# A change to a kernel

A Trainium2 kernel in raw Bass. Each change is traced through the code before it is run; then its result is given, and at the end why.

## The inputs

From the reference program:

~~~python
D_MODEL = 1024
BATCH = 1
SEQ = 256
DEPTH = 1
MEM_LEN = 256
HEAD_DIM = 64
MIX_WIDTH = D_MODEL
DA_WIDTH = MIX_WIDTH // 2
SB_WIDTH = MIX_WIDTH - DA_WIDTH
DA_HEADS = DA_WIDTH // (2 * HEAD_DIM)
DA_V = 2 * HEAD_DIM
SB_HEADS = SB_WIDTH // HEAD_DIM
DA_Q_COLS = DA_HEADS * 2 * HEAD_DIM
DA_K_COLS = DA_HEADS * 2 * HEAD_DIM
DA_V_COLS = DA_HEADS * DA_V
SB_COLS = SB_HEADS * HEAD_DIM
IN_COLS = DA_Q_COLS + DA_K_COLS + DA_V_COLS + 3 * SB_COLS
ROT_DIM = HEAD_DIM // 4
ROPE_THETA = 500000.0
X_HEADS = 4
X_HEAD_DIM = D_MODEL // X_HEADS
D_FF = 4 * D_MODEL
Q_BLOCK = 128
EPS = 1e-6
ROPE_THETA_2 = 10000.0
NORM_EPS = 1e-6
NEG = -1e30
NSA_HEADS = 12
NSA_KV_GROUPS = 3
NSA_HPG = NSA_HEADS // NSA_KV_GROUPS
CMP_BLOCK = 32
CMP_STRIDE = 16
CMP_HIDDEN = 256
SLC_BLOCK = 64
SLC_TOPK = 16
WIN_SIZE = 512
SLC_Q_BLOCK = 64
WIN_Q_BLOCK = 128
DIL_PAIRS = ((128, 1), (512, 4), (2048, 16))
DIL_GROUPS = len(DIL_PAIRS)
DIL_HPG = 4
DIL_HEADS = DIL_GROUPS * DIL_HPG
def setup_inputs(seed=0):
    out = dict(first_inputs(seed))
    for name, value in second_inputs(seed + 1).items():
        if name != "x":
            out[name + "_2"] = value
    return out
def setup_inputs(seed=0):
    import zlib
    import numpy as np
    out = dict(_drawn_inputs(seed))
    spreads = {}
    factors = {'lambda_k1': 3.127,
     'lambda_q2': 3.306,
     'g_subln': 4.834,
     'g_cross': 8.0,
     'g_mem': 8.0,
     'g_mlp': 3.211,
     'norm1_g_2': 7.557,
     'q_norm_a_2': 8.0,
     'k_norm_cmp_2': 8.0,
     'k_norm_slc_2': 8.0,
     'k_norm_win_2': 8.0,
     'cmp_k_pos_2': 5.913,
     'q_norm_b_2': 8.0,
     'k_norm_b_2': 8.0,
     'norm2_g_2': 8.825,
     'cmp_v_pos_2': 6.064}
    for name, (base, spread) in spreads.items():
        noise = np.random.default_rng([zlib.crc32(name.encode()), seed]).standard_normal(out[name].shape)
        drawn = base * np.exp(spread * noise) if base else spread * noise
        out[name] = __import__('jax').numpy.asarray(drawn.astype(out[name].dtype))
    for name, factor in factors.items():
        out[name] = (out[name] * factor).astype(out[name].dtype)
    return out
~~~

## The kernel

This version passes the check below. Parts that the changes do not touch are left out, as marked.

~~~python
import math
from contextlib import ExitStack
import numpy as np
import concourse.bass as bass
from concourse import mybir
D = 1024
S = 256
P = 128
NT = S // P
KT = D // P
HD = 64
EPS = 1e-6
# ... lines 13 to 16 left out
QA, KC, VC, KS, VS, KW, VW, GA, QB, KB, VB, GM = (
# ... lines 18 to 58 left out
def build(nc, a, out):
# ... lines 60 to 62 left out
    with ctx:
        def sb(name, shape, dt=f32):
            return ctx.enter_context(nc.sbuf_tensor(name, shape, dt))
        def sem(name):
            return ctx.enter_context(nc.semaphore(name))
# ... lines 68 to 79 left out
        AR = sb("arena", [P, 16712])
# ... lines 81 to 87 left out
        def bank(b, n=1):
            return PS[:, 512 * b:512 * (b + n)]
# ... lines 90 to 109 left out
        u2 = AR[:, 0:2 * GM].rearrange("p (t c) -> p t c", t=NT)
# ... lines 111 to 123 left out
        hg = u2[:, :, 1024:2048]
# ... lines 125 to 132 left out
        r45 = rstd_n[:, 10:12]
# ... lines 134 to 159 left out
        smax = small(24)
        cden = small(24)
        dl = [small(24) for _ in range(4)]
        d8 = [small(8) for _ in range(3)]
        cwork = gbuf[0][:, :]
        hx, hu = cwork[:, 0:192], cwork[:, 192:384]
        kva, ksq = cwork[0:15, 0:192], cwork[0:15, 192:384]
        kcd = gbuf[1][0:15, 512:896]
        kcT1, kcT2 = cwork[0:15, 384:448], cwork[0:15, 448:512]
        kvb = cwork[0:15, 800:992]
        kcB = cwork[:, 576:672]
        hrow = cwork[:, 768:1024]
        pcT = [cwork[:, 0:512], cwork[:, 672:928]]
        scb = gbuf[1][:, 512:872]
        raw_loaded = [sem(f"raw_loaded{i}") for i in range(3)]
        x_loaded, mem_loaded, cst_loaded = sem("x_loaded"), sem("mem_loaded"), sem("cst_loaded")
        msk_loaded, misc_loaded = sem("msk_loaded"), sem("misc_loaded")
        gain_loaded = [sem(f"gain_loaded{i}") for i in range(7)]
        out_stored = sem("out_stored")
        hi_done = sem("hi_done")
        lo_done = sem("lo_done")
        lo_first = sem("lo_first")
        hi_first = sem("hi_first")
        raw_part, gT_loaded, memT_loaded = [sem(f"raw_part{i}") for i in range(3)], sem("gT_loaded"), sem("memT_loaded")
        lam_loaded = sem("lam_loaded")
        xT_loaded = [sem("xT_loaded0"), sem("xT_loaded1")]
        split_hi, split_lo = sem("split_hi"), sem("split_lo")
        w1_loaded = sem("w1_loaded")
        raw_used = sem("raw_used")
        idle_ready = sem("idle_ready")
        hg_ready, hg_var, h_scaled = sem("hg_ready"), sem("hg_var"), sem("h_scaled")
# ... lines 191 to 196 stand in the diff
        xn_ready = sem("xn_ready")
        norm_sq = sem("norm_sq")
        norm_used = sem("norm_used")
        src_ready = sem("src_ready")
        masks_ready = sem("masks_ready")
        rope_arg = sem("rope_arg")
        rope_sin = sem("rope_sin")
        lam_arg, lam_exp = sem("lam_arg"), sem("lam_exp")
        qk_ready = sem("qk_ready")
        sc_done = sem("sc_done")
        mx_done = sem("mx_done")
        diff_done = sem("diff_done")
        ex_done = sem("ex_done")
        tr_done = sem("tr_done")
        pt_done = sem("pt_done")
        xden_done, xscale_done, xo_hi = sem("xden_done"), sem("xscale_done"), sem("xo_hi")
        pv_done = sem("pv_done")
        post_done = sem("post_done")
        sub_sq, sub_y0 = sem("sub_sq"), sem("sub_y0")
        ya_ready, ya_done, ya_hi, ya_lo = sem("ya_ready"), sem("ya_done"), sem("ya_hi"), sem("ya_lo")
        sb_hi, sb_lo = sem("sb_hi"), sem("sb_lo")
        z_done, z_ln = sem("z_done"), sem("z_ln")
        tri_ready, z_hi, z_lo = sem("tri_ready"), sem("z_hi"), sem("z_lo")
        z_sp, z_cum, z_at, z_pv = sem("z_sp"), sem("z_cum"), sem("z_at"), sem("z_pv")
        up_evac = sem("up_evac")
        sq_ready = sem("sq_ready")
        a_hi, a_lo = sem("a_hi"), sem("a_lo")
        hn_sq, hn_ss, hn_y0, hn_done = sem("hn_sq"), sem("hn_ss"), sem("hn_y0"), sem("hn_done")
        at_ready, ge_arg, ge_sig, hid_ready = (sem("at_ready"), sem("ge_arg"), sem("ge_sig"),
                                               sem("hid_ready"))
        kc_sq, kc_ss, kc_y0, kc_ready = sem("kc_sq"), sem("kc_ss"), sem("kc_y0"), sem("kc_ready")
# ... lines 228 to 241 left out
        strips, halves = [], []
        def col_strip(w, c0, width, mode, x):
            src = w[0].rearrange("(k p) n -> p k n", p=P)
            strips.append(dict(mode=mode, w=width, x=x))
            for q in range(2):
                halves.append((src[:, 4 * q:4 * q + 4, c0:c0 + width], 4 * width, len(strips) - 1))
        def row_strip(parts, x, k0, first=False, last=False, mode="acc"):
            strips.append(dict(mode=mode, w=D, x=x, k0=k0, first=first, last=last))
            for w, r0 in parts:
                src = w[0, r0:r0 + 2 * P, :].rearrange("(k p) n -> p k n", p=P)
                halves.append((src, 2048, len(strips) - 1))
        def mlp_strips(up, down, x, ax):
            def u(j):
                col_strip(up, 512 * j, 512, "up", x)
                strips[-1]["j"] = j
            def d(j):
                row_strip([(down, 512 * j), (down, 512 * j + 256)], ax, 4 * (j % 2), j == 0, j == 7, "down")
                strips[-1]["j"] = j
# ... lines 260 to 264 left out
        for c, mode in enumerate(("tok", "tok", "tok", "T", "T", "tok")):
            col_strip(a["w_in"], 512 * c, 512, mode, 0)
        for c in range(4):
            col_strip(a["w_xkv"], 512 * c, 512, "T" if c < 2 else "tok", 1)
# ... lines 269 to 274 left out
        MLP1 = len(strips)
        mlp_strips(a["w_up"], a["w_down"], 1, 0)
        IN2 = len(strips)
        for c in range(9):
            if c == 5:
                RAW_W1 = len(halves)
                halves.append((a["cmp_k_w1_2"][0].rearrange("(k p) n -> p k n", p=P)[:, 0:8, :], 2048, None))
            col_strip(a["w_in_2"], 512 * c, min(512, GM - 512 * c), "tok", 1)
        for c in range(4):
            col_strip(a["w_in_2"], GM + 512 * c, 512, "tok", 1)
        row_strip([(a["w_o_a_2"], 0), (a["w_o_a_2"], 256)], 0, 0, True, False)
        row_strip([(a["w_o_a_2"], 512), (a["w_o_b_2"], 0)], 0, 4, False, True, "mixed")
        for c in range(2):
            row_strip([(a["w_out_2"], 512 * c), (a["w_out_2"], 512 * c + 256)], 1, 4 * c, c == 0, c == 1)
        MLP2 = len(strips)
        mlp_strips(a["w_up_2"], a["w_down_2"], 0, 1)
        NS = len(strips)
        def pieces(s, q, size):
            return [(0, size // 2), (size // 2, size)] if q == 0 or s < 2 else [(0, size)]
        HI_COUNT = {}
        for s in range(NS):
            for q in range(2):
                for i in range(len(pieces(s, q, 2))):
                    HI_COUNT[s, q, i] = len(HI_COUNT)
        def los(n):
            return n - 1 - (n >= RAW_W1)
        LO_SHARED = {(1, 0): 5, (2, 0): 6, (2, 1): 7}
        W1_PARTS = [(kT.rearrange("p (k n) -> p k n", n=256), "cmp_k_w1_2", 8, 6),
                    (gbuf[1][:, 512:1024].rearrange("p (k n) -> p k n", n=256), "cmp_k_w1_2", 14, 2),
                    (u2[:, 0, 2560:4096].rearrange("p (k n) -> p k n", n=256), "cmp_v_w1_2", 0, 6),
                    (u2[:, 1, 2560:4096].rearrange("p (k n) -> p k n", n=256), "cmp_v_w1_2", 6, 6),
                    (AR[:, 16200:16712].rearrange("p (k n) -> p k n", n=256), "cmp_v_w1_2", 12, 2),
                    (xn[:, 1, 512:1024].rearrange("p (k n) -> p k n", n=256), "cmp_v_w1_2", 14, 2)]
        half_of = {}
        for n, (_, _, s) in enumerate(halves):
# ... lines 310 to 316 stand in the diff
                turn += 1
                banks = [d["pair"], d["pair"] + 1]
            elif d["mode"] == "up":
                continue
# ... lines 321 to 327 stand in the diff
                    pair_user[b] = evacs
        HALVED = [s for s, d in enumerate(strips) if s and not d.get("last")]
        def weights_free(eng, s, part):
            if part == 0 and s in HALVED:
                eng.wait_ge(half_done, HALVED.index(s) + 1)
            else:
                eng.wait_ge(strip_done, s + 1)
        BANKED = [s for s, d in enumerate(strips) if d.get("last")]
        GAIN_OF = {11: 2, 15: 3, IN2 + 16: 6}
        def yb_bank(b):
            return 4 + b
        def tb_at(n):
            return 4 + (n - TB_Y2 if n >= TB_Y2 else n) % 4
        MLP_TURNS = FF // 512 // 2 - 1
        def up_strip(base, j):
            return base + (0 if j == 0 else 2 * j - 1)
        def down_strip(base, j):
            return base + (15 if j == 7 else 2 * j + 2)
        units = []
        for t, hs in [(0, (0, 1)), (0, (2, 3)), (1, (0,)), (1, (1,)), (1, (2,)), (1, (3,))]:
            w = P * (t + 1)
            segs = []
            for c in range(2):
                for hh in hs:
                    r = slice(64 * c, 64 * c + 64)
                    segs.append(dict(
                        row=64 * c, qk=[(qaT[r, 256 * hh + P * t:256 * hh + P * t + P], kaT[r, 256 * hh:256 * hh + w])],
                        v=[u_va[:, k, P * hh:P * hh + P] for k in range(t + 1)], vw=P))
            units.append(dict(kind="diff", t=t, hs=hs, w=w, segs=segs, pr=pr1, mask=(w - P, maskb(C_CAUS, P))))
        U_X = len(units)
        for hh in range(4):
# ... lines 359 to 362 left out
        for t in range(NT):
            w = P * (t + 1)
            n = 4 if t == 0 else 2
            for u in range(12 // n):
                hs = tuple(range(n * u, n * u + n, 2)) + tuple(range(n * u + 1, n * u + n, 2))
                segs = []
                for hh in hs:
                    r = slice(64 * (hh % 2), 64 * (hh % 2) + 64)
                    g = hh // 4
                    segs.append(dict(
                        row=r.start, qk=[(qbT[r, 256 * (hh // 2) + P * t:256 * (hh // 2) + P * t + P],
                             kbT[r, 256 * (hh // 2):256 * (hh // 2) + w])],
                        v=[u2[:, k, VB + 64 * hh:VB + 64 * hh + 64] for k in range(t + 1)], vw=64))
# ... lines 376 to 378 left out
        for t in range(NT):
            w = P * (t + 1)
            for u, branches in [(u, (0, 1)) for u in range(6)] if t == 0 else [(u, (b,)) for u in range(6) for b in range(2)]:
                hs = (2 * u, 2 * u + 1)
                segs = []
                for hh in hs:
                    r = slice(64 * (hh % 2), 64 * (hh % 2) + 64)
                    g = hh // 4
                    for b in branches:
                        vcol, kc = (VS, VW)[b], 768 * b + 256 * g
                        segs.append(dict(
                            row=r.start, qk=[(qT[r, 256 * (hh // 2) + P * t:256 * (hh // 2) + P * t + P], kT[r, kc:kc + w])],
                            v=[u2[:, k, vcol + 64 * g:vcol + 64 * g + 64] for k in range(t + 1)], vw=64))
# ... lines 392 to 433 left out
        def _(sp):
# ... lines 435 to 449 left out
            for n, (src, size, s) in enumerate(halves):
# ... lines 451 to 462 left out
                if n >= 3:
                    if n in (3, 4):
                        sp.wait_ge(lo_first, 2 * (n - 2))
                    elif n - 3 == RAW_W1:
# ... lines 467 to 499 left out
        def _(pool):
# ... lines 501 to 520 left out
            for s in range(NS):
# ... lines 522 to 524 left out
                if s == IN2 + 13:
                    pool.wait_ge(dl_weights, 1)
                    for t in range(NT):
                        o = u2[:, t, 512:1280].rearrange("p (s c) -> p s c", c=64)
# ... lines 529 to 532 left out
                        G.tensor_tensor(u2[:, t, 512:768], u2[:, t, 512:768], u2[:, t, 768:1024],
                                        ALU.add).then_inc(pool_step, 1)
                        pool.wait_ge(pool_step, 2 * t + 2)
                        G.tensor_tensor(xn[:, t, 768:1024], u2[:, t, 512:768], u2[:, t, 1024:1280],
# ... lines 537 to 554 left out
        def _(act):
# ... lines 556 to 560 left out
            def norm_stats(i, src):
# ... lines 562 to 566 left out
                link(nc.scalar.activation(nr_n[:, c], ss_n[:, c], ACT.Ln, scale=1.0 / D, bias=eps))
                nc.scalar.activation(y0_n[:, c], nr_n[:, c], ACT.Exp, scale=-0.5).then_inc(norm_sq, 1)
            strip_n = [0]
            def hi(s, part=None):
                assert s == strip_n[0]
                strip_n[0] += part != 0
                for q, n in enumerate(half_of[s]):
                    if part is not None and q != part:
                        continue
                    if s >= 2:
                        weights_free(act, s - 2, q)
                    for i, (c0, c1) in enumerate(pieces(s, q, halves[n][1])):
                        if i == 0 and n == 2:
                            act.wait_ge(raw_part[2], 16)
                        else:
                            raw_wait(act, n)
                        nc.scalar.activation(HI[s % 2][:, 2048 * q + c0:2048 * q + c1], RAW[n % 3][:, c0:c1],
                                             ACT.Copy).then_inc(hi_done, 1)
            tb = [0]
            fill = [0]
            def fill_hi(b0=0, b1=4):
                buf, done = FILLS[fill[0]]
                act.wait_ge(strip_done, done)
                for b in range(b0, b1):
# ... lines 591 to 594 left out
                    nc.scalar.activation(dst[:, :, P * t:P * t + P], src, ACT.Copy).then_inc(tb_hi, 1)
# ... lines 596 to 623 left out
            def split(buf, src, k0):
                for k in range(k0, k0 + 4):
                    c = slice(S * k, S * k + S)
                    nc.scalar.activation(XH[buf][:, c], src[:, c], ACT.Copy,
                                         scale=gT[:, KT * buf + k:KT * buf + k + 1]).then_inc(split_hi, 1)
# ... lines 629 to 631 left out
            def first_hi(n, i):
# ... lines 633 to 636 left out
                nc.scalar.activation(HI[0][:, 2048 * n + 1024 * i:2048 * n + 1024 * i + 1024],
                                     RAW[n][:, 1024 * i:1024 * i + 1024], ACT.Copy).then_inc(hi_done, 1)
# ... lines 639 to 669 left out
            def sb_to_hi(half):
                act.wait_ge(z_pv, 2 * half + 2)
                nc.scalar.activation(sb_cols(XH, half), bank(2), ACT.Copy).then_inc(sb_hi, 1)
            def ya_to_hi(t):
                act.wait_ge(ya_done, t + 1)
                nc.scalar.activation(ya_cols(XH, t), ya_tile, ACT.Copy, scale=gsub).then_inc(ya_hi, 1)
            hi(9)
            for half in range(2):
# ... lines 678 to 687 left out
                for j in js:
                    link(nc.scalar.activation(sbz[j % 2], sbz[j % 2], ACT.Exp, scale=-1.0))
                for j in js:
                    nc.scalar.activation(sbz[j % 2], sbz[j % 2], ACT.Ln, bias=1.0).then_inc(z_ln, 1)
                if half == 0:
                    act.wait_ge(sub_sq, 1)
                    link(nc.scalar.activation(y0_s, ss_s, ACT.Ln, scale=1.0 / P, bias=eps))
                if half == 0:
                    for j in js:
                        act.wait_ge(z_sp, j + 1)
                        nc.scalar.activation(XH[0][:, 768 * j:768 * j + 768], sbz[j], ACT.Copy).then_inc(z_hi, 1)
                    nc.scalar.activation(y0_s, y0_s, ACT.Exp, scale=-0.5).then_inc(sub_y0, 1)
# ... lines 700 to 721 left out
            def cross_scale(n):
                act.wait_ge(xden_done, n - U_X + 1)
                for t in range(NT):
                    p = pr1[n % 2][:, 256 * t:256 * t + 256]
                    x = nc.scalar.activation(p, p, ACT.Copy, scale=den[:, 4 * n + t:4 * n + t + 1])
                x.then_inc(xscale_done, 1)
            def cross_hi(n):
                act.wait_ge(pv_done, n + 1)
                nc.scalar.activation(cross_out(XH, n), bank(7), ACT.Copy).then_inc(xo_hi, 1)
# ... lines 731 to 749 left out
            def mlp(base, a0, abuf, before):
                for i in range(2, 16):
                    hi(base + i)
                    for j in range(8):
                        if up_strip(0, j) == i - 2:
                            act.wait_ge(sq_ready, a0 + j + 1)
                            act.wait_ge(strip_done, down_strip(base, j - 2) + 1 if j >= 2 else before)
                            c = slice(1024 * (j % 2), 1024 * (j % 2) + 1024)
                            nc.scalar.activation(XH[abuf][:, c], act_q, ACT.Copy).then_inc(a_hi, 1)
            mlp(MLP1, 0, 0, MLP1)
            def squares(i, src, t):
                link(nc.scalar.activation(sq_junk, src[:, t, :], ACT.Square,
                                          accum_out=ss_n[:, 2 * i + t:2 * i + t + 1]))
            hi(IN2)
            fill_hi_between(IN2 + 1)
            act.wait_ge(src_ready, 3)
            squares(4, h, 0)
            squares(4, h, 1)
            hi(IN2 + 2, 0)
            act.wait_ge(hg_ready, 3)
            squares(5, hg, 0)
            act.wait_ge(hg_ready, 4)
            squares(5, hg, 1)
            nc.scalar.activation(lams[:, 0:1], ss_n[:, 11:12], ACT.Copy).then_inc(norm_sq, 1)
            act.wait_ge(hg_var, 2)
            link(nc.scalar.activation(nr_n[:, 8:12], t_nr1[:, 0:4], ACT.Ln))
            nc.scalar.activation(y0_n[:, 8:12], nr_n[:, 8:12], ACT.Exp, scale=-0.5).then_inc(norm_sq, 1)
            hi(IN2 + 2, 1)
            hi(IN2 + 3, 0)
            act.wait_ge(hg_var, 3)
            for t in range(NT):
                nc.scalar.activation(h[:, t, :], hg[:, t, :], ACT.Copy,
                                     scale=rstd_n[:, 8 + t:9 + t]).then_inc(h_scaled, 1)
            def head_squares(i, col, heads):
                c = 384 * (i == 2)
                v = sqb[:, c:c + 128 * heads].rearrange("p (t c) -> p t c", t=NT)
                if i:
                    act.wait_ge(hn_done, 1 if i == 2 else i)
                nc.scalar.activation(v, u2[:, :, col:col + 64 * heads], ACT.Square).then_inc(hn_sq, 1)
            def head_roots(i, heads, n=1):
                act.wait_ge(hn_ss, i + 1)
# ... lines 791 to 796 stand in the diff
            head_roots(0, 12)
            hi(IN2 + 4)
            act.wait_ge(evac_done, strips[IN2 + 3]["evac"])
            head_squares(1, KS, 3)
            head_squares(2, KW, 3)
            hi(IN2 + 5, 0)
            head_roots(2, 6, 2)
            hi(IN2 + 5, 1)
            hi(IN2 + 6)
            nc.scalar.activation(sgn.rearrange("p (t c) -> p t c", t=NT), u2[:, :, GA:GA + 36],
                                 ACT.Sigmoid).then_inc(sg_sig, 1)
            act.wait_ge(ge_arg, 1)
            nc.scalar.activation(hu, hu, ACT.Sigmoid, scale=2.0 * math.sqrt(2.0 / math.pi)).then_inc(ge_sig, 1)
            act.wait_ge(tb_done, TB_W2)
            act.wait_ge(hid_ready, 1)
            nc.scalar.activation(ksq, bank(4 + (TB_W2 - 1) % 4)[0:15, 0:192], ACT.Square).then_inc(kc_sq, 1)
            act.wait_ge(kc_ss, 1)
            link(nc.scalar.activation(y0_h[0:15, 0:3], ss_h[0:15, 0:3], ACT.Ln, scale=1.0 / HD, bias=eps[0:15, :]))
            nc.scalar.activation(y0_h[0:15, 0:3], y0_h[0:15, 0:3], ACT.Exp, scale=-0.5).then_inc(kc_y0, 1)
            hi(IN2 + 7)
            act.wait_ge(evac_done, strips[IN2 + 5]["evac"])
# ... lines 818 to 829 stand in the diff
                exps(n)
                if n - U_A in (1, 2):
                    hi(IN2 + 12, n - U_A - 1)
                if n - U_A in (14, 15):
                    hi(IN2 + 13, n - U_A - 14)
                if n == U_N + 2:
                    act.wait_ge(dl_den, 1)
                    nc.scalar.activation(dl[0], dil_den, ACT.Ln).then_inc(dl_ln, 1)
                if n == U_N + 4:
                    act.wait_ge(dl_arg, 1)
                    nc.scalar.activation(dl[1], dl[1], ACT.Exp).then_inc(dl_exp, 1)
            tb[0] = TB_Y2
            fill_hi()
            hi(IN2 + 14)
            act.wait_ge(gates_in, 4)
            for c, w in ((QB, 1536), (QA, 512)):
                nc.scalar.activation(u2[:, :, c:c + w], u2[:, :, c:c + w], ACT.Sigmoid).then_inc(gates_sig, 1)
            hi(IN2 + 15)
            fill_hi_between(IN2 + 16)
            hi(MLP2)
            fill_hi_between(MLP2 + 1, lambda: row_stats(6, h, 4))
            mlp(MLP2, 8, 1, MLP2)
        @block.vector
        def _(dve):
            chain = [0]
            V = nc.vector
            marked = [0]
            bcasts = [0]
            def link(ins):
                chain[0] += 1
                ins.then_inc(dve_step, 1)
# ... lines 861 to 902 left out
            def fill_lo_block(b):
                buf, done = FILLS[fill[0]]
                dve.wait_ge(strip_done, done)
# ... lines 906 to 922 left out
            def evac(s, dst, scale=None, rows=None, rb=False, rB=rB):
                d = strips[s]
                dve.wait_ge(strip_done, s + 1)
                src = bank(d["pair"], 2)
                if d["mode"] == "tok":
                    src = src.rearrange("p (t c) -> p t c", t=NT)[:, :, 0:d["w"]]
                if rows is not None:
                    V.tensor_tensor(dst, src, bc(rows.unsqueeze(2), [P, NT, d["w"]]), ALU.mult).then_inc(evac_done, 1)
                elif rb:
                    V.scalar_tensor_tensor(dst.rearrange("p (c u) -> p c u", u=S),
                                           src.rearrange("p (c u) -> p c u", u=S), scale,
                                           bc(rB.unsqueeze(1), [P, 4, S]), ALU.mult, ALU.mult).then_inc(evac_done, 1)
                elif scale is None:
                    V.tensor_copy(dst, src).then_inc(evac_done, 1)
                else:
                    V.tensor_scalar(dst, src, scale, None, ALU.mult).then_inc(evac_done, 1)
                dve.wait_ge(evac_done, d["evac"])
            def bank_wait(r, b):
                if b < 3:
                    dve.wait_ge(bank_done, 3 * r + b + 1)
                else:
                    dve.wait_ge(strip_done, BANKED[r] + 1)
# ... lines 945 to 947 left out
            def residual(s, gain):
# ... lines 949 to 962 left out
                if gain is not None:
                    signal(evac_done, 1)
# ... lines 965 to 1022 left out
            evac(0, u_qa, rows=rstd_n[:, 0:2])
            lo_part(2, 0, 1)
            evac(1, u_ka, rows=rstd_n[:, 0:2])
# ... lines 1026 to 1041 left out
            evac(2, u_va, rows=rstd_n[:, 0:2])
# ... lines 1043 to 1050 left out
            evac(3, qsT, 0.125, rb=True)
            for x, dst, scale in ((0, qaT, 0.125), (1, kaT, 1.0)):
                for b in range(2):
                    tb_take(lambda src: V.tensor_scalar(dst[:, 512 * b:512 * b + 512], src, scale, None, ALU.mult))
# ... lines 1055 to 1059 left out
            evac(4, ksT, 1.0, rb=True)
# ... lines 1061 to 1063 left out
            evac(5, u_vs, rows=rstd_n[:, 0:2])
# ... lines 1065 to 1104 left out
            def early_diff(i):
                if i == 2:
                    evac(6, kmT[:, 0:1024], 1.0, rb=True, rB=rBm)
            def hook_diff(i):
                if i == 7:
                    evac(7, kmT[:, 1024:2048], 1.0, rb=True, rB=rBm)
# ... lines 1111 to 1134 left out
            for half in range(2):
# ... lines 1136 to 1150 left out
                evac(8 + half, vm[:, :, 512 * half:512 * half + 512], rows=rstd_n[:, 2:4])
# ... lines 1152 to 1156 left out
            evac(12, qxT[:, 0:1024], 0.0625, rb=True)
# ... lines 1158 to 1176 left out
            evac(13, qxT[:, 1024:2048], 0.0625, rb=True)
# ... lines 1178 to 1194 left out
            def activate(j, done, a0, abuf, i=None):
                def at(count, per_turn):
                    return count if i is None else i * per_turn + count
                dve.wait_ge(strip_done, at(done, 4))
# ... lines 1199 to 1265 left out
            def head_norm(i, col, heads, outs):
                dve.wait_ge(tables_ready, i + 1)
                T1, T2 = T12[i % 2]
                x = u2[:, :, col:col + 64 * heads].rearrange("p t (m c) -> p t m c", c=HD)
# ... lines 1270 to 1289 left out
            def u2_evac(c):
                evac(IN2 + c, u2[:, :, 512 * c:512 * c + strips[IN2 + c]["w"]], rows=r45)
# ... lines 1292 to 1294 left out
            def key_norms():
# ... lines 1296 to 1299 left out
                for b, col in ((0, KS), (1, KW)):
                    T1, T2 = T12[(1 + b) % 2]
                    x = u2[:, :, col:col + 192].rearrange("p t (m c) -> p t m c", c=HD)
# ... lines 1303 to 1328 left out
            u2_evac(0)
            u2_evac(1)
            x = u2[:, :, QA:QA + 768].rearrange("p t (m c) -> p t m c", c=HD)
            head_norm(0, QA, 12, [x])
            dve.wait_ge(h_scaled, NT)
            u2_evac(2)
            signal(at_ready, 1)
            u2_evac(3)
# ... lines 1337 to 1358 left out
            u2_evac(4)
# ... lines 1360 to 1374 left out
            u2_evac(5)
# ... lines 1376 to 1380 left out
            kd = kcd.rearrange("p (g d c) -> p g d c", g=3, d=2)
            kv = kvb.rearrange("p (g c) -> p g c", g=3)
            vg = vcB.rearrange("p (g i c) -> p g i c", g=3, i=4)
            vsrc = src[:, 256:448].rearrange("p (g c) -> p g c", g=3)
            for i in range(1, 4):
                V.tensor_copy(vg[32 * i:32 * i + 15, :, i, :], vsrc[32 * i:32 * i + 15])
            dve.wait_ge(kc_sq, 1)
            V.tensor_reduce(ss_h[0:15, 0:3], ksq.rearrange("p (g c) -> p g c", g=3), AX.X, ALU.add).then_inc(kc_ss, 1)
            V.tensor_tensor(ka, k3, bc(kcT1.unsqueeze(1), [15, 3, 64]), ALU.mult)
            for z in range(2):
                V.tensor_tensor(kv[:, :, 32 * z:32 * z + 32], k3[:, :, 32 - 32 * z:64 - 32 * z],
                                bc(kcT2[:, 32 * z:32 * z + 32].unsqueeze(1), [15, 3, 32]), ALU.mult)
            V.tensor_copy(vg[0:15, :, 0, :], vsrc[0:15]).then_inc(tb_evac, 1)
            tb[0] += 1
            dve.wait_ge(tb_evac, tb[0])
            link(V.tensor_tensor(kva, kva, kvb, ALU.add))
            dve.wait_ge(kc_y0, 1)
            newton(rs_h[0:15, 0:3], ss_h[0:15, 0:3], y0_h[0:15, 0:3], HD)
            for d in range(2):
                last = V.tensor_tensor(kd[:, :, d], ka, bc(rs_h[0:15, 0:3].unsqueeze(2), [15, 3, HD]), ALU.mult)
            last.then_inc(kc_ready, 1)
            dve.wait_ge(kc_ready, 2)
            for b in range(3):
                tb_take(lambda src: V.tensor_copy(kT[:, 512 * b:512 * b + 512], src))
            dve.wait_ge(tb_done, tb[0] + 1)
            src = bank(tb_at(tb[0]))[:, 0:48].rearrange("p (g c) -> p g c", g=3)[:, :, 0:15]
            kb = kcB.rearrange("p (g z c) -> p g z c", g=3, z=2)
            link(V.tensor_copy(kb[0:64, :, 0, 0:15], src[0:64]))
            V.tensor_copy(kb[64:128, :, 1, 0:15], src[64:128]).then_inc(tb_evac, 1)
            tb[0] += 1
            dve.wait_ge(tb_evac, tb[0])
# ... lines 1412 to 1418 stand in the diff
            cmm = cst[:, C_CMM:C_CMM + 30].rearrange("p (t c) -> p t c", t=NT)
            tb_take(lambda src: V.tensor_tensor(
                s4, src[:, 0:384].rearrange("p (t m c) -> p t m c", t=NT, m=12)[:, :, :, 0:15],
                bc(cma.unsqueeze(2), [P, NT, 12, CMP_N]), ALU.add))
            link(V.tensor_reduce(smax, s3, AX.X, ALU.max))
            V.tensor_tensor(s3, s3, bc(smax.unsqueeze(2), [P, 24, CMP_N]), ALU.subtract).then_inc(cs_arg, 1)
            link(V.memset(pc, 0.0))
            dve.wait_ge(sg_sig, 1)
            dve.wait_ge(cs_exp, 1)
            link(V.tensor_reduce(cden, s3, AX.X, ALU.add))
            link(V.reciprocal(cden, cden))
            g4 = sgn.rearrange("p (t m b) -> p t m b", t=NT, b=3)
            c3 = cden.rearrange("p (t m) -> p t m", t=NT)
            link(V.tensor_tensor(c3, c3, g4[:, :, :, 0], ALU.mult))
# ... lines 1433 to 1445 stand in the diff
                if c + 512 <= 768:
                    tb_take(lambda src: V.tensor_copy(xn[:, t, c:c + 512], src))
                else:
                    dve.wait_ge(tb_done, tb[0] + 1)
                    src = bank(tb_at(tb[0]))
                    link(V.tensor_copy(xn[:, t, c:768], src[:, 0:768 - c]))
                    V.tensor_copy(xn[:, t + 1, 0:c + 512 - 768], src[:, 768 - c:512]).then_inc(tb_evac, 1)
                    tb[0] += 1
                    dve.wait_ge(tb_evac, tb[0])
            for b in range(3):
                tb_take(lambda src: V.tensor_copy(kbT[:, 512 * b:512 * b + 512], src))
            def post_nsa(n, u):
                k = len(u["segs"])
                nb = len(u["branches"])
                t, h0, b0 = u["t"], u["hs"][0], u["branches"][0]
                link(V.reciprocal(coef[:, 0:k].rearrange("p (r s) -> p r s", r=2), den_of(n)[0]))
                cv = coef[:, 0:k].rearrange("p (m b) -> p m b", b=nb)
                link(V.tensor_tensor(cv, cv, g4[:, t, h0:h0 + 2, 1 + b0:1 + b0 + nb], ALU.mult))
                w = comb2[:, 0:64 * k]
                V.tensor_tensor(w.rearrange("p (s c) -> p s c", c=64),
                                bank(7)[:, 0:64 * k].rearrange("p (s c) -> p s c", c=64),
                                bc(coef[:, 0:k].unsqueeze(2), [P, k, 64]), ALU.mult).then_inc(post_done, 1)
                dve.wait_ge(post_done, n + 1)
                wv = w.rearrange("p (m b c) -> p m b c", b=nb, c=64)
                y = xn[:, t, 64 * h0:64 * h0 + 128].rearrange("p (m c) -> p m c", c=64)
                for b in range(nb):
                    link(V.tensor_tensor(y, y, wv[:, :, b], ALU.add))
            def post_dil(n, u):
                k = len(u["segs"])
                c = 512 + 64 * u["hs"][0]
                V.tensor_copy(u2[:, u["t"], c:c + 64 * k].rearrange("p (s r c) -> p r s c", r=2, c=64),
                              bank(7)[:, 0:64 * k].rearrange("p (r s c) -> p r s c", r=2, c=64)).then_inc(post_done, 1)
            gate_cols = [QB, QB + 512, QB + 1024, QA]
            def gate_evac(g):
                s = IN2 + 9 + g
                dve.wait_ge(strip_done, s + 1)
                src = bank(strips[s]["pair"], 2).rearrange("p (t c) -> p t c", t=NT)
                V.tensor_tensor(u2[:, :, gate_cols[g]:gate_cols[g] + 512], src,
                                bc(r45.unsqueeze(2), [P, NT, 512]), ALU.mult).then_inc(evac_done, 1)
                dve.wait_ge(evac_done, strips[s]["evac"])
# ... lines 1486 to 1525 left out
            for b in range(4):
# ... lines 1527 to 1529 left out
                link(V.tensor_tensor(bank(b), bank(b), u2[:, t, gate_cols[n]:gate_cols[n] + 512], ALU.mult))
                gb = u2[:, t, gate_cols[2 + n]:gate_cols[2 + n] + 512]
# ... lines 1532 to 1535 left out
            signal(evac_done, 1)
# ... lines 1537 to 1543 left out
        def _(pe):
# ... lines 1545 to 1558 left out
                pe.wait_ge(row_step, row_n[0])
            def three(dst, xh, xl, wh, wl, start, stop, w_stationary):
                pairs = [(xh, wh), (xh, wl), (xl, wh)] if not w_stationary else [(xh, wh), (xl, wh), (xh, wl)]
                for i, (x, w) in enumerate(pairs):
                    l, r = (w, x) if w_stationary else (x, w)
                    last = T.matmul(dst, l, r, start=start and i == 0, stop=stop and i == 2,
                                    skip_group_check=w_stationary)
                return last
            def steps_of(s):
                m = strips[s]["mode"]
                outer = NT if m == "tok" else 4
                inner = 4 if m in ("acc", "down", "mixed") else KT
                parts = 2 if s in HALVED else 1
                inner //= parts
                return [(o, inner * z + k) for z in range(parts) for o in range(outer) for k in range(inner)]
            def strip(s, first=0, last=None, fill_waits={}, i=None, evac_wait=True):
                def at(count, per_turn):
                    return count if i is None else i * per_turn + count
                steps = steps_of(s)
                last = len(steps) if last is None else last
                d = strips[s]
                m, w = d["mode"], d["w"]
                hi_, lo_ = HI[s % 2], LO[s % 2]
                xh, xl = XH[d["x"]], XL[d["x"]]
                if first == 0:
                    pe.wait_ge(lo_done, at(los(half_of[s][0]), 8))
                    if (s, 0) in LO_SHARED:
                        pe.wait_ge(lo_first, LO_SHARED[s, 0])
                    if m == "up":
                        if d["j"] >= 2 or ups[0] >= 8:
                            pe.wait_ge(up_evac, at(ups[0] - 1, 2))
# ... lines 1590 to 1595 stand in the diff
                b0 = 4 + 2 * (d["j"] % 2) if m == "up" else d.get("pair", 0)
                for n_step, (o, k) in enumerate(steps[first:last]):
                    if n_step in fill_waits:
                        pe.wait_ge(tb_evac, fill_waits[n_step])
                    if first + n_step == (len(steps) // 2 if s in HALVED else 2 if m in ("acc", "down", "mixed") else 4):
                        pe.wait_ge(lo_done, at(los(half_of[s][1]), 8))
                        if (s, 1) in LO_SHARED:
                            pe.wait_ge(lo_first, LO_SHARED[s, 1])
                    if m == "tok":
                        c = 2048 * (k // 4) + w * (k % 4)
                        x0 = S * k + P * o
                        x = three(bank(b0 + o)[:, 0:w], xh[:, x0:x0 + P], xl[:, x0:x0 + P],
                                  hi_[:, c:c + w], lo_[:, c:c + w], k == 0, k == KT - 1, False)
                    elif m in ("T", "up"):
                        c = 2048 * (k // 4) + w * (k % 4) + P * o
                        dst = PS[:, 512 * b0 + S * o:512 * b0 + S * o + S]
                        x = three(dst, xh[:, S * k:S * k + S], xl[:, S * k:S * k + S],
                                  hi_[:, c:c + P], lo_[:, c:c + P], k == 0 and o % 2 == 0, k == KT - 1, True)
                    else:
                        t, n = o % 2, o // 2
                        c = 1024 * k + 512 * n
                        x0 = S * (d["k0"] + k) + P * t
                        b = o
                        start, stop = d["first"] and k == 0, d["last"] and k == 3
                        if m == "mixed":
                            start, stop = k == 2, k in (1, 3)
                            b = yb_bank(o) if k >= 2 else o
                        x = three(bank(b), xh[:, x0:x0 + P], xl[:, x0:x0 + P],
                                  hi_[:, c:c + 512], lo_[:, c:c + 512], start, stop, False)
                        if d["last"] and k == 3 and o < 3:
                            x.then_inc(bank_done, 1)
                    if s in HALVED and first + n_step == len(steps) // 2 - 1:
                        x.then_inc(half_done, 1)
                if last == len(steps):
                    x.then_inc(strip_done, 1)
# ... lines 1631 to 1656 left out
            def filled_strip(s):
                blocks = 8 if strips[s]["mode"] in ("T", "up") else 4
# ... lines 1659 to 1669 left out
            def head_T(src, n_pairs):
                for b in range(n_pairs // 2):
                    dst = tb_bank()
                    for q in range(4):
                        pair, t = 2 * b + q // 2, q % 2
                        last = T.transpose(dst[:, P * q:P * q + P], src(pair, t), ident)
# ... lines 1676 to 1744 left out
            def first_strip():
                d, hi_, lo_, xh, xl = strips[0], HI[0], LO[0], XH[0], XL[0]
# ... lines 1747 to 1750 left out
                for (x, w), k0 in order:
                    if w == "h" and k0 == 0:
                        pe.wait_ge(hi_first, 1)
                    elif w == "h":
# ... lines 1755 to 1758 left out
                    for k in (k0, k0 + 1):
                        for o in range(NT):
                            last = T.matmul(bank(d["pair"] + o), xs[x][:, S * k + P * o:S * k + P * o + P],
                                            ws[w][:, 512 * k:512 * k + 512], start=x + w == "hh" and k == 0,
                                            stop=x + w == "hl" and k == 7, skip_group_check=True)
                last.then_inc(strip_done, 1)
# ... lines 1765 to 1775 left out
            for u in (u_qa, u_ka):
                head_T(lambda pair, t: u[:, t, P * pair:P * pair + P], 4)
# ... lines 1778 to 1782 left out
            pe.wait_ge(evac_done, strips[2]["evac"])
            pe.wait_ge(split_lo, 2 * KT)
            def hook1(i):
# ... lines 1786 to 1789 left out
                if i == 0:
                    pe.wait_ge(rb_taken, 2)
                    pe.wait_ge(evac_done, strips[5]["evac"])
# ... lines 1793 to 1838 left out
            for half in range(2):
# ... lines 1840 to 1856 left out
                pe.wait_ge(evac_done, strips[7]["evac"])
# ... lines 1858 to 1892 left out
            pe.wait_ge(evac_done, strips[12]["evac"])
# ... lines 1894 to 1902 left out
            pe.wait_ge(evac_done, strips[13]["evac"])
# ... lines 1904 to 1925 left out
            for pairs in ((0, 1), (2,)):
                dst = tb_bank()
                for q, pair in enumerate(pairs):
                    for t in range(NT):
                        c = KC + P * pair
                        last = T.transpose(dst[:, P * (2 * q + t):P * (2 * q + t) + P], u2[:, t, c:c + P], ident)
# ... lines 1932 to 1934 left out
            head_T(lambda pair, t: u2[:, t, QA + P * pair:QA + P * pair + P], 6)
# ... lines 1936 to 1970 left out
            head_T(lambda pair, t: kd[pair // 3][:, t, pair % 3, :], 6)
# ... lines 1972 to 1979 left out
            dst = tb_bank()
            for t in range(NT):
                for pair in range(6):
                    c = 16 * (12 * t + 2 * pair)
                    last = T.matmul(dst[:, c:c + 32], qT[:, 256 * pair + P * t:256 * pair + P * t + P],
                                    kcB[:, 32 * (pair // 2):32 * (pair // 2) + 32], start=True, stop=True)
            last.then_inc(tb_done, 1)
            strip(IN2 + 7)
            strip(IN2 + 8)
            pe.wait_ge(pc_ready, 1)
            for lo4, hi4 in ((0, 4), (4, 6)):
                dst = tb_bank()
                for q in range(lo4, hi4):
                    last = T.transpose(dst[:, P * (q - lo4):P * (q - lo4) + P], pc[:, P * q:P * q + P], ident)
                last.then_inc(tb_done, 1)
            pe.wait_ge(hn_done, 4)
            head_T(lambda pair, t: u2[:, t, QB + P * pair:QB + P * pair + P], 6)
            strip(IN2 + 9)
            pe.wait_ge(pc_ready, 2)
            dsts = [tb_bank() for _ in range(3)]
            for b, dst in enumerate(dsts):
                for q in (2 * b, 2 * b + 1):
                    last = T.matmul(dst[:, 256 * (q % 2):256 * (q % 2) + 256], pcT[q // 4][:, P * (q % 4):P * (q % 4) + P],
                                    vcB[:, 256 * (q % 3):256 * (q % 3) + 256], start=True, stop=True)
                last.then_inc(tb_done, 1)
            strip(IN2 + 10, 0, 8)
            pe.wait_ge(hn_done, 5)
            head_T(lambda pair, t: u2[:, t, KB + P * pair:KB + P * pair + P], 6)
            strip(IN2 + 10, 8)
            pe.wait_ge(tb_evac, tb[0])
            def hook2(i):
# ... lines 2011 to 2016 stand in the diff
                    strip(IN2 + 12, 16 * (k - 13) // 15, 16 * (k - 12) // 15)
            unit_loop(U_A, NU, hook2)
            assert tb[0] == TB_Y2, tb[0]
            fill(7, {3: NU})
            row_strips(IN2 + 13)
            strip(IN2 + 15, 0, 4, {0: tb[0] - 1, 2: tb[0]}, evac_wait=False)
            fill_block(2)
            strip(IN2 + 15, 4, 6)
            fill_block(3)
            strip(IN2 + 15, 6)
            pe.wait_ge(tb_evac, tb[0])
            last_strip(IN2 + 16)
            mlp_products(MLP2, NS)
def _pieces():
    rest, out = 2 * math.pi, []
    for bits in (8, 9, 9):
        e = math.floor(math.log2(rest))
        q = 2.0 ** (e - bits + 1)
        p = math.floor(rest / q) * q
        out.append(p)
        rest -= p
    return out + [float(np.float32(rest))]
TWO_PI = _pieces()
PI_LOW = float(np.nextafter(np.float32(math.pi), np.float32(0)))
TB_Y2 = 41
TB_W2 = 25
_INS = ["x", "mem", "g_mix", "w_in", "lambda_q1", "lambda_k1", "lambda_q2", "lambda_k2",
        "g_subln", "w_out", "g_cross", "g_mem", "w_xq", "w_xkv", "w_xo", "g_mlp", "w_up", "w_down",
        "g_final", "norm1_g_2", "w_in_2", "q_norm_a_2", "k_norm_cmp_2", "k_norm_slc_2", "k_norm_win_2",
        "cmp_k_pos_2", "cmp_k_w1_2", "cmp_k_w2_2", "cmp_v_pos_2", "cmp_v_w1_2", "cmp_v_w2_2",
        "q_norm_b_2", "k_norm_b_2", "w_o_a_2", "w_o_b_2", "w_out_2", "norm2_g_2", "w_up_2", "w_down_2"]
def kernel(**inputs):
# ... lines 2049 to 2067 left out
    aps["gT"] = nc.dram_tensor("in_gT", v.shape, _mybir.dt.float32, kind="ExternalInput").ap()
# ... lines 2069 to 2074 left out
~~~

## The check

Each version is built for the chip and then run in the instruction-level simulator with its race detector on. The run must end, and the outputs must be finite and agree with the reference within bounds. A version can fail by a data race, a semaphore race, a deadlock, NaN or inf, wrong values, a read of memory that it has not written, or a refusal by the build. The simulator fills memory that was never written with NaN and refuses most reads of bytes that still belong to an earlier tile.

## Change 1, to the kernel above

~~~diff
--- before.py
+++ after.py
@@ -191,6 +191,7 @@
         strip_done = sem("strip_done")
         half_done = sem("half_done")
         evac_done = sem("evac_done")
+        evac_act = sem("evac_act")
         tb_done = sem("tb_done")
         tb_hi = sem("tb_hi")
         tb_evac = sem("tb_evac")
@@ -310,7 +311,9 @@
             if s is not None:
                 half_of.setdefault(s, []).append(n)
         W1_AT = (half_of[IN2 + 2][1], half_of[IN2 + 3][0], half_of[IN2 + 3][1])
-        evacs, pair_user, turn = 0, {b: 0 for b in range(6)}, 0
+        ACT_EVACS = (IN2 + 6, IN2 + 7, IN2 + 8)
+        evacs, evacs_act, turn = 0, 0, 0
+        pair_user, pair_user_act = {b: 0 for b in range(6)}, {b: 0 for b in range(6)}
         for s, d in enumerate(strips):
             if d["mode"] in ("tok", "T"):
                 d["pair"] = 4 if s == 2 else 0 if 6 <= s <= 9 or IN2 + 11 <= s < IN2 + 13 else 2 * (turn % 2)
@@ -321,7 +324,13 @@
             else:
                 banks = [0, 1, 2, 3]
             d["need_evac"] = max(pair_user[b] for b in banks)
-            if d["mode"] in ("tok", "T") or d["last"]:
+            d["need_act"] = max(pair_user_act[b] for b in banks)
+            if s in ACT_EVACS:
+                evacs_act += 1
+                d["evac_act"] = evacs_act
+                for b in banks:
+                    pair_user_act[b] = evacs_act
+            elif d["mode"] in ("tok", "T") or d["last"]:
                 evacs += 1
                 d["evac"] = evacs
                 for b in banks:
@@ -791,6 +800,14 @@
                 m = 2 * heads
                 link(nc.scalar.activation(y0_h[:, 0:m], ss_h[:, 0:m], ACT.Ln, scale=1.0 / HD, bias=eps))
                 nc.scalar.activation(y0_h[:, 0:m], y0_h[:, 0:m], ACT.Exp, scale=-0.5).then_inc(hn_y0, n)
+            def u2_scaled(c):
+                s = IN2 + c
+                act.wait_ge(strip_done, s + 1)
+                w, b0 = strips[s]["w"], strips[s]["pair"]
+                for t in range(NT):
+                    x = nc.scalar.activation(u2[:, t, 512 * c:512 * c + w], bank(b0 + t)[:, 0:w], ACT.Copy,
+                                             scale=r45[:, t:t + 1])
+                x.then_inc(evac_act, 1)
             hi(IN2 + 3, 1)
             act.wait_ge(evac_done, strips[IN2 + 1]["evac"])
             head_squares(0, QA, 12)
@@ -818,12 +835,17 @@
             head_squares(3, QB, 12)
             hi(IN2 + 8)
             head_roots(3, 12)
+            u2_scaled(6)
             act.wait_ge(cs_arg, 1)
             nc.scalar.activation(scb[:, :], scb[:, :], ACT.Exp).then_inc(cs_exp, 1)
-            hi(IN2 + 9)
-            act.wait_ge(evac_done, strips[IN2 + 6]["evac"])
+            hi(IN2 + 9, 0)
+            u2_scaled(7)
+            hi(IN2 + 9, 1)
+            act.wait_ge(evac_act, 1)
             head_squares(4, KB, 12)
-            hi(IN2 + 10)
+            hi(IN2 + 10, 0)
+            u2_scaled(8)
+            hi(IN2 + 10, 1)
             head_roots(4, 12)
             hi(IN2 + 11)
             for n in range(U_A, NU):
@@ -1412,7 +1434,6 @@
             signal(kc_ready, 1)
             x = u2[:, :, QB:QB + 768].rearrange("p t (m c) -> p t m c", c=HD)
             head_norm(3, QB, 12, [x])
-            u2_evac(6)
             s4 = scb[:, :].rearrange("p (t m c) -> p t m c", t=NT, m=12)
             s3 = scb[:, :].rearrange("p (s c) -> p s c", c=CMP_N)
             cma = cst[:, C_CMA:C_CMA + 30].rearrange("p (t c) -> p t c", t=NT)
@@ -1433,13 +1454,12 @@
             link(V.tensor_tensor(s4, s4, bc(cmm.unsqueeze(2), [P, NT, 12, CMP_N]), ALU.mult))
             V.tensor_tensor(pc.rearrange("p (s c) -> p s c", c=32)[:, :, 0:15], s3,
                             bc(cden.unsqueeze(2), [P, 24, CMP_N]), ALU.mult).then_inc(pc_ready, 1)
-            u2_evac(7)
             tb_take(lambda src: V.tensor_copy(pcT[0], src))
             tb_take(lambda src: V.tensor_copy(pcT[1], src[:, 0:256]))
             signal(pc_ready, 1)
             for b in range(3):
                 tb_take(lambda src: V.tensor_scalar(qbT[:, 512 * b:512 * b + 512], src, 0.125, None, ALU.mult))
-            u2_evac(8)
+            dve.wait_ge(evac_act, 1)
             head_norm(4, KB, 12, [u2[:, :, KB:KB + 768].rearrange("p t (m c) -> p t m c", c=HD)])
             for b in range(3):
                 t, c = divmod(512 * b, 768)
@@ -1590,6 +1610,8 @@
                         ups[0] += 1
                     elif d["need_evac"] and evac_wait:
                         pe.wait_ge(evac_done, d["need_evac"])
+                        if d["need_act"]:
+                            pe.wait_ge(evac_act, d["need_act"])
                     if m == "down":
                         a_n[0] += 1
                         pe.wait_ge(a_lo, at(a_n[0], 2))
@@ -2011,6 +2033,7 @@
                 k = i - U_A
                 if k == 0:
                     pe.wait_ge(evac_done, strips[IN2 + 10]["evac"])
+                    pe.wait_ge(evac_act, 3)
                 if k < 13:
                     strip(IN2 + 11, 16 * k // 13, 16 * (k + 1) // 13)
                 elif 13 <= k < 28:
~~~

### Trace

1. The hunks in order.
 - Semaphore `evac_act` is added.
 - The planning loop gains `ACT_EVACS` (IN2+6, 7, 8), `evacs_act`, `pair_user_act` and `d["need_act"]`; those three strips stop counting in `evac_done`.
 - ACT gains `u2_scaled(c)`: it reads two PSUM banks and `r45`, writes `u2[:, t, 512*c:512*c+w]`, and increments `evac_act`.
 - The ACT stream gets `u2_scaled(6)`, `(7)`, `(8)`; `hi(IN2+9)` and `hi(IN2+10)` are split in parts; the wait before `head_squares(4, ...)` becomes `evac_act` 1.
 - DVE loses `u2_evac(6)`, `(7)`, `(8)` and gains a wait for `evac_act` 1 before `head_norm(4)`.
 - PE waits `need_act` in `strip` and `evac_act` 3 in `hook2`.

2. Planning numbers. `d["pair"]` is `2 * (turn % 2)`, with `turn` advancing on tok and T strips. Strips 0 to 9, 12 and 13 are evacuated as column strips by printed lines, so twelve turns precede IN2 and IN2+c gets pair 2*(c%2) for c up to 10. Thus IN2+6 has banks 0,1; IN2+7 has 2,3; IN2+8 has 0,1; IN2+9 has 2,3; IN2+10 has 0,1. IN2+11 and IN2+12 are forced to 0.
 `evac_act` numbers are 1, 2, 3. `need_act` is 0 for IN2+6 and IN2+7, 1 for IN2+8, 2 for IN2+9, 3 for IN2+10 onwards. `need_evac` for IN2+8 falls back to the number of IN2+4, which is nonzero, so the nested `if d["need_act"]` is reached.

3. Do later `evac_done` numbers still agree? DVE's increments fall by three in its stream, and every later printed wait takes `strips[s]["evac"]` or `d["need_evac"]` from the same loop. The order on DVE is then IN2+5, IN2+9 and on, as numbered. A printed lookup of `strips[IN2 + 6..8]["evac"]` remains nowhere: the one ACT had is replaced, and `evac()` is no longer called for them. Consistent.

4. Layout of `u2_scaled`. In `strip`, tok mode writes `bank(b0 + o)[:, 0:w]` for token tile o. The old `evac` took `bank(d["pair"], 2)` as (t c), so tile t sat in bank pair+t. The new code reads `bank(b0 + t)[:, 0:w]` and scales by `r45[:, t:t + 1]`, the same factor as `rows=r45`. Widths are 512, 512 and `min(512, GM - 4096)`. Destinations match `u2_evac`.

5. Is the operand legal? ACT reads fp32 PSUM and writes SBUF with a [P,1] SBUF scale. The Trainium skill's ScalarE page states scale may be a per-partition pointer and that copy is filler in every table set, so no wrong-set result arises. `cross_scale` uses the same form with `den`.
 Who writes `r45`? DVE does, before `u2_evac(0)`, which reads it. ACT has passed `head_roots(0, 12)`, whose wait `hn_ss` 1 comes from DVE after that. Written and ordered.

6. PSUM reuse. Strip IN2+8 overwrites banks 0,1 after `evac_act` 1, which is attached to the t=1 activation. Does it cover t=0? The skill's PSUM page calls the ScalarE queue strict FIFO, and the increment fires on completion of the second read of the same stream. `cross_scale` marks only its last instruction in the same way. IN2+9 waits 2 for banks 2,3; IN2+10 waits 3 for banks 0,1. Transposes here use `tb_at` numbers 4 to 7, so DVE takes do not share a bank with ACT's reads. No collision.

7. Could ACT overwrite staged weights? `W1_PARTS` puts `cmp_v_w1_2` in `u2[:, 0, 2560:4096]` and `u2[:, 1, 2560:4096]`, and strips 6 and 7 write 3072:4096. Before `hi(IN2 + 7)` ACT waits `tb_done` at `TB_W2` and `hid_ready`; it then squares the bank of that product. The hidden layer, made from W1, is an input to that product, so the W1 reads are over. `u2_scaled(6)` comes later on ACT and also waits strip_done IN2+7. Closed by `act.wait_ge(tb_done, TB_W2)`.

8. Overlap with DVE. With 768-wide QA, three-group keys and 36 gates, QB is 1956:2724, KB 2724:3492, VB 3492:4260. While `u2_scaled(6)` writes 3072:3584, DVE is in the tail of `head_norm(3, QB, ...)`, whose x is 1956:2724. Disjoint. The scratch of `head_norm` is left out, so it is not judged.
 `u2_scaled(7)` writes 3584:4096 and `(8)` writes 4096:4260. The in-place KB norm stops at 3492, so running beside them is harmless. KB columns 3072:3492 come from strip 6 alone on ACT, hence `evac_act` 1 on DVE suffices; columns 2724:3072 come from DVE's own strip 5.
 Later `gate_evac(2)` writes 2980:3492 over strip 6 data, after the same DVE wait.

9. `head_squares(4, KB, 12)` reads strip 6's data on ACT itself. `act.wait_ge(evac_act, 1)` stands before it, so the read after write is not left to queue order.

10. Who reads VB? The units' `v` slices, on PE. The old order came through the wait for IN2+10's DVE evacuation, which no longer implies IN2+8. New: `pe.wait_ge(evac_act, 3)` at k == 0. Could `unit_loop` issue a V read before that hook? Even so, `strip(IN2 + 10, 0, 8)` has already waited `need_act` 3 on PE. Closed twice.

11. Deadlock, first transfer. `u2_scaled(6)` waits strip IN2+6, before IN2+7 on PE, with its weights made by `hi(IN2 + 6)` earlier on ACT. Before it, `head_roots(3, 12)` waits `hn_ss` 4 from DVE, which needs `head_squares(3)`, earlier on ACT, and DVE's takes of the kd transposes, whose PE work precedes strip IN2+7. Strip IN2+8 waits `evac_act` 1 and nothing ACT awaits before that point needs strip IN2+8: `hi(IN2+8)` needs only IN2+6 to be done.

12. Deadlock, the rest. `cs_arg` comes from DVE after the score product, issued on PE before strip IN2+7. `hi(IN2+9, 0)` waits the half of IN2+7; `u2_scaled(7)` waits its end; `hi(IN2+9, 1)` needs that same end through `weights_free`. No new dependency on a later strip.
 `head_squares(4)` waits `hn_done` 4, from DVE after `hn_y0`, already supplied. `hi(IN2+10, 0)` waits the half of IN2+8, which of ACT's evacuations needs only `evac_act` 1. `u2_scaled(8)` and part 1 wait its end. PE's IN2+9 needs `evac_act` 2, already issued, and IN2+10 needs 3, obtainable with no DVE step in between. PE's wait for `hn_done` 5 follows `head_roots(4)`, behind only strip IN2+8. No cycle.

13. Does splitting `hi` break its assertion? `strip_n[0] += part != 0` adds 0 for part 0 and 1 for part 1, so IN2+9 and IN2+10 assert equal in both calls, and `hi_done` counts keep their order.

14. Semaphore race: every `evac_act` increment is on ACT's FIFO stream, one per strip, never cleared. A wait for 1, 2 or 3 is met by one particular increment.

15. Weighing. Buffer reuse, bank reuse, numbering and waits all close on printed lines. The riskiest access is PE's read of VB, no longer implied by DVE's count; `need_act` 3 at IN2+10 and the hook wait close it. The remaining doubt is in left-out scratch placement. The forecast is a pass.

Verdict before the run: it passes the check (chance of passing: 87 in 100).

### Result

The version passed the check. It also gave the right result on a Trainium2 chip.

## Why change 1 passed

A near version failed with a data race:

~~~text
RaceCondition: Single-core race (core 0)
READ(arena) without proper synchronization with prior op WRITE(arena) which is Activation instruction #264, but this READ is only synchronized with Activation instructions through #263.
Prior Instruction I-1568 : ACT Activation wait:S[strip_done]>=39 out=[dt.float32@arena_set+3072:[[16712, 128], [1, 512]]] in=[dt.float32@ps_set:[[4096, 128], [1, 512]], 0, dt.float32@small_set+141:[[1662, 128], [1, 1]], 0] func=ActivationFunctionType.Copy 
[cut]
~~~

From that version to this one:

~~~diff
--- before.py
+++ after.py
@@ -842,4 +842,5 @@
             u2_scaled(7)
             hi(IN2 + 9, 1)
+            act.wait_ge(evac_act, 1)
             head_squares(4, KB, 12)
             hi(IN2 + 10, 0)
~~~

The place most easily broken is ACT reading what ACT has just written. `u2_scaled(6)` writes `u2[:, t, 512 * c:512 * c + w]`, columns 3072:3584, and `head_squares(4, KB, 12)` later reads 2724:3492 for both token tiles, so 3072:3492 is shared. Both stand on one engine, and `act.wait_ge(evac_act, 1)` between them makes the order explicit.

The near version differs by that line alone. Its message names the write: an ACT Copy waiting for `strip_done` 39, into arena from 3072, 512 wide, read from PSUM offset 0. That is the t = 0 half of `u2_scaled(6)`. The reader's own line is cut; it is likely the square of `head_squares(4, ...)`, since the added wait directly precedes that call.

The deciding rule, that on ScalarE queue position does not order a read after a write, follows from the message together with the one-line repair, since the reader's line is cut. The Trainium skill's VectorE page agrees: it calls such a read unsafe without a semaphore and reports a ScalarE accumulator output read stale as the next operand. The increment sits on the t = 1 activation, `x.then_inc(evac_act, 1)`; the simulator's pass shows it accepts that as covering t = 0. This version was also right on the chip. The near version on a chip: not run.

The trace in hindsight. The forecast was right. Step 9 decided it: it placed the wait before `head_squares(4, KB, 12)` and refused to rely on queue order. Step 15 ranked the `VB` read as riskiest, while the near run failed at the access of step 9.

Step 12, "obtainable with no DVE step in between", is false: between `u2_scaled(7)` and `u2_scaled(8)`, `head_squares(4, ...)` waits `hn_done` 4. PE itself waits for that before `strip(IN2 + 9)`, so no cycle follows.

Step 12, "behind only strip IN2+8", is false: `head_roots(4, 12)` also waits `hn_ss` 5.

Step 10, "which no longer implies IN2+8", is false as written: DVE evacuates IN2+10 only after that strip is done, and PE starts that strip only after waiting `evac_act` 3, so the implication now runs through PE instead of DVE's own order.

Step 8 left the `head_norm` scratch unjudged, and step 11 rested on a left-out line, the place of strip IN2+6 on PE. The passing run settles both for the simulator.

To carry over. When an evacuation moves onto the engine that also reads its result, check that a semaphore wait that covers that engine's write, or an explicit drain, stands between the write and its own later read.
